# Pooling block, then decayed attention over prompt and paged cache

A Trainium2 kernel in raw Bass, and a series of changes to it. Each change is traced through the code, then its result is given.

A first block of engine programs runs the pooling layer over `NG` groups of weight chunks, and a second block, `attend`, runs the attention over the prompt and over the paged cache of each sample. In `attend` the sync engine loads K and V pages, the tensor engine forms scores, transposes and value products, the scalar engine takes exponentials and evacuates PSUM, and the vector engine takes maxima, normalises and combines. Sample values for one batch accumulate in `ps_b[:, 0:256]`; the vector engine's `sample_out` multiplies them into `o_raw` and reduces that into `o_n`, and the pool queue stores `o_n` to `o_smp`, from which `os_tm` is later loaded. The sample exponentials and values run one batch behind the prompt part, so `sample_out(b)` belongs to rows `b * NQ - NQ`, and b = `NB` is handled after the loops. Ordering between engines and DMAs inside a block is by semaphores counted by hand.

## The inputs

The reference program's inputs, by name, type and shape:

~~~text
x_prompt: float32 [1, 1024, 1024]
x_sample: float32 [8, 4, 1024]
state_pool: float32 [1, 8, 15, 2048]
cache_k: float32 [1, 320, 128, 16, 64]
cache_v: float32 [1, 320, 128, 16, 64]
cache_logf: float32 [1, 320, 128, 16]
page_table: int32 [8, 32]
norm_g: float32 [2, 1024]
w_in_pool: float32 [1, 1024, 4096]
pool_mix: float32 [1, 4, 512, 512]
pool_scale: float32 [1, 2048]
w_out_pool: float32 [1, 2048, 1024]
w_in_attn: float32 [1, 1024, 4112]
b_forget: float32 [1, 16]
w_out_attn: float32 [1, 1024, 1024]
final_norm: float32 [1024]
~~~

## The kernel

This version passes the check below. Parts that the changes do not touch are left out, as marked.

~~~python
from contextlib import ExitStack
import numpy as np
import concourse.bass as bass
from concourse import mybir
F32 = mybir.dt.float32
F32R = mybir.dt.float32r
BF16 = mybir.dt.bfloat16
I32 = mybir.dt.int32
ALU = mybir.AluOpType
ACT = mybir.ActivationFunctionType
AX = mybir.AxisListType.X
P = 128
DM = 1024
SEQ = 1024
NB, NQ = 8, 4
TS = NB * NQ
PW = 2048
WINDOWS = (2, 4, 8, 16)
NG = len(WINDOWS)
CTX = 15
NH, HD = 16, 64
PAGES, PAGE = 32, 128
PAST = PAGES * PAGE
KT8 = DM // P
TT = SEQ // P
EPS = 1e-6
NEG = -1e30
AUG = HD + 2
QSCALE = HD ** -0.5
PAD = 16
SEG = CTX + NQ
U_S = PAD + SEQ
UW = U_S + NB * SEG
GC = CTX + TS
C_ID, C_SUM4, C_SEL = 0, 128, 160
C_MQ, C_NEG, C_TRI = 288, 544, 800
C_CAUS, C_INV, C_HM = 928, 1056, 1072
C_END = 1076
QBLOCKS = (0, 7, 1, 6, 2, 5, 3, 4)
# ... lines 40 to 59 left out
CHUNKS = [("u", 0), ("u", 1), ("u", 2), ("u", 3), ("z", 0), ("m", 0), ("z", 1), ("m", 1), ("z", 2),
          ("o", 0), ("o", 1), ("m", 2), ("z", 3), ("m", 3), ("o", 2), ("o", 3)]
NCH = len(CHUNKS)
C_L0 = NG * NCH
CR_W = 2
# ... lines 65 to 67 left out
def before(kinds, n):
    return sum(CHUNKS[i][0] in kinds for i in range(n))
def build(nc, x_prompt, x_sample, state_pool, cache_k, cache_v, cache_logf, page_table, norm_g,
# ... lines 71 to 74 left out
    def internal(name, shape):
        return nc.dram_tensor(name, shape, F32, kind="Internal").ap()
# ... lines 77 to 81 left out
    with ExitStack() as ctx:
        base = (nc.sbuf_base + 63) // 64 * 64
        at = [base]
        def place(name, shape, dt=F32, where=None):
            n = int(np.prod(shape[1:])) * (2 if dt == BF16 else 4)
            off = at[0] if where is None else where
            if where is None:
                at[0] = off + (n + 31) // 32 * 32
            return nc.alloc_sbuf_tensor_at(name, list(shape), dt, offset=off)
        def sem(name):
            return ctx.enter_context(nc.semaphore(name))
# ... lines 93 to 134 left out
        def big_at(n):
            return big + 4 * n
# ... lines 137 to 141 left out
        AT_PO, AT_Y, AT_U = 22528, 30720, 34816
# ... lines 143 to 149 left out
        AT_X = AT_U + 3 * UW + 48
# ... lines 151 to 162 left out
        LW = SEQ + TS
# ... lines 164 to 176 left out
        KR, VR = 8, 8
# ... lines 178 to 194 left out
        ps_a = ctx.enter_context(nc.psum_tensor("ps_a", [P, 1024], F32))
        ps_b = ctx.enter_context(nc.psum_tensor("ps_b", [P, 1024], F32))
        b4, b5, b6, b7 = (ctx.enter_context(nc.psum_tensor(f"b{i}", [P, 512], F32)) for i in range(4, 8))
# ... lines 198 to 203 left out
        pool_free, go_free, pool_held = sem("pool_free"), sem("go_free"), sem("pool_held")
        smp_used, tile_done, pe_b7, pe_o = sem("smp_used"), sem("tile_done"), sem("pe_b7"), sem("pe_o")
        pe_nt, pe_nts, pe_tm, pe_tail = sem("pe_nt"), sem("pe_nts"), sem("pe_tm"), sem("pe_tail")
        act_hi, act_px, act_b7, act_u, act_z = (sem(n) for n in ("act_hi", "act_px", "act_b7", "act_u", "act_z"))
        act_ss, act_sq, act_nt, act_t, act_lf = (sem(n) for n in ("act_ss", "act_sq", "act_nt", "act_t", "act_lf"))
        dve_c, dve_lo, dve_px, dve_pool = sem("dve_c"), sem("dve_lo"), sem("dve_px"), sem("dve_pool")
        dve_m, dve_mf, dve_o, dve_xt = sem("dve_m"), sem("dve_mf"), sem("dve_o"), sem("dve_xt")
        dve_var, dve_xn, dve_nt, dve_nts = sem("dve_var"), sem("dve_xn"), sem("dve_nt"), sem("dve_nts")
        dve_dec = sem("dve_dec")
        dve_lf, dve_tm, dve_tot, dve_tail = sem("dve_lf"), sem("dve_tm"), sem("dve_tot"), sem("dve_tail")
        dve_cst, dve_wf = sem("dve_cst"), sem("dve_wf")
        PX_L0, B7_L0 = NG * 12, NG * B7
        N_SMALL = 16 * 6
        def tile_ps(parity):
            return ps_b if parity else ps_a
        dense = nc.Block()
        block = dense.__enter__()
        @block.sync
        def _(sp):
# ... lines 223 to 225 left out
            with sp.Fori(0, NG) as g:
# ... lines 227 to 229 left out
                for n, (kind, i) in enumerate(CHUNKS):
# ... lines 231 to 233 left out
                    if kind in "uz":
                        col = g * 512 + ((PW if kind == "z" else 0) + 128 * i)
                        sp.dma_start(dst[:, :].rearrange("p (k n) -> p k n", n=P),
                                     w_in_pool[0].rearrange("(k p) c -> p k c", p=P)[:, :, bass.ds(col, P)])\
                          .then_inc(ld_w[n % 2], 16)
                    elif kind == "m":
                        sp.dma_start(dst[:, 0:512].rearrange("p (c n) -> p c n", n=P),
                                     pool_mix[0, bass.ds(g, 1), :, 128 * i:128 * i + 128]
                                     .rearrange("o (c p) n -> p (o c) n", p=P)).then_inc(ld_w[n % 2], 16)
                    else:
                        row = g * 512 + 256 * (i // 2)
                        half = i % 2
# ... lines 246 to 274 left out
        def hold(pool):
            pool.sem_inc(pool_held, 1)
        @block.gpsimd
        def _(pool):
            pool.sem_inc(go_free, 1)
            pool.sem_inc(pool_free, 1)
            pool.dma_start(pool_sample[0, :, 0:CTX - NQ, :], state_pool[0, :, NQ:CTX, :]).then_inc(st_pool, 16)
            with pool.Fori(0, NG) as g:
# ... lines 283 to 287 left out
                pool.wait_ge(st_pool, g * 32 + 48)
                pool.sem_inc(go_free, 1)
            def stores(f):
                pool.wait_ge(act_t, f * 4 + 3)
# ... lines 292 to 309 left out
                pool.wait_ge(st_tm, f * 32 + 32)
                pool.sem_inc(pool_free, 1)
            stores(0)
            pool.wait_ge(dve_lf, 6)
# ... lines 314 to 325 left out
        def _(act):
# ... lines 327 to 331 left out
            act.dma_start(idx[:, :], page_table.rearrange("(t b) g -> (b g) t", t=2), allow_slow_non_contiguous=True).then_inc(ld_small, 16)
            act.sem_inc(act_px, 1)
            act.sem_inc(act_b7, 1)
            act.sem_inc(act_z, 1)
            act.sem_inc(act_t, 1)
            act.wait_ge(ld_small, N_SMALL)
            def norm(n):
                act.wait_ge(dve_cst, 1)
                if n == 0:
                    act.wait_ge(ld_x, 48)
                else:
                    act.wait_ge(dve_o, 2 + NG * 32)
                for i in range(TT):
# ... lines 345 to 355 left out
            def hi(c, slot, raw, width=1024):
                act.wait_ge(tile_done, c + 1)
                nc.scalar.copy(w_hi[slot][:, 0:width], raw[:, 0:width]).then_inc(act_hi, 1)
            def px(smp):
                act.wait_ge(smp_used, smp)
                nc.scalar.copy(px_sb[:, :], b6[:, 0:P]).then_inc(act_px, 1)
            def group(g, last):
                act.wait_ge(pe_b7, g * B7 + (B7 + 1))
                nc.scalar.copy(st_t[:, :, :].rearrange("p i r -> p (i r)"), b7[:, 0:480]).then_inc(act_b7, 1)
                for n, (kind, i) in enumerate(CHUNKS):
                    if kind != "o":
                        px(g * NCH + (n + 1 + CR_W))
                    if n < NCH - 1:
                        act.wait_ge(ld_w[(n + 1) % 2], g * (8 * 16) + 16 * ((n + 1) // 2 + 1))
                        hi(g * NCH + (n + 1), (n + 1) % 2, w_raw[(n + 1) % 2], 512 if CHUNKS[n + 1][0] == "m" else 1024)
                    elif not last:
                        act.wait_ge(ld_w[0], g * (8 * 16) + (8 * 16 + 16))
# ... lines 373 to 422 left out
            def proj(f, last):
                for n in range(4):
# ... lines 425 to 444 left out
                    elif n == 2:
# ... lines 446 to 449 left out
                        nc.scalar.copy(ks_tm[:, bass.ds(f * P, P)], b7[0:TS, 0:P]).then_inc(act_b7, 1)
                    else:
                        act.wait_ge(spill, 16)
                        act.wait_ge(dve_xn, 18)
# ... lines 454 to 464 left out
        def _(pe):
            pe.sem_inc(smp_used, CR_W)
            pe.sem_inc(tile_done, CR_W)
            pe.sem_inc(pe_b7, B7)
            pe.wait_ge(dve_cst, 1)
            def norm(n):
# ... lines 471 to 487 left out
            def three(ps, pairs):
                last = len(pairs) - 1
                for j, (ah, al, bh, bl) in enumerate(pairs):
                    nc.tensor.matmul(ps, ah, bh, start=j == 0, stop=False)
                    nc.tensor.matmul(ps, ah, bl, start=False, stop=False)
                    mm = nc.tensor.matmul(ps, al, bh, start=False, stop=j == last)
                return mm
            def sample_tile(raw, acts, nk):
                for k in range(nk):
                    q = k % 4
                    mm = nc.tensor.matmul(b6[32 * q:32 * q + TS, 0:P], acts[:, k, :], raw[:, P * k:P * k + P],
                                          start=k < 4, stop=k >= nk - 4, tile_position=(0, 32 * q))
                mm.then_inc(smp_used, 1)
            def prompt_tile(ps, slot, hi, lo, nk):
                for half in range(2):
                    c = slice(512 * half, 512 * half + 512)
                    mm = three(ps[:, c], [(w_hi[slot][:, P * k:P * k + P], w_lo[slot][:, P * k:P * k + P],
                                           hi[:, k, c], lo[:, k, c]) for k in range(nk)])
                mm.then_inc(tile_done, 1)
            def add_parts():
                nc.tensor.matmul(b7[:, 0:TS], px_sb[:, :], sum4, start=True, stop=True).then_inc(pe_b7, 1)
            norm(0)
            with pe.Fori(0, NG) as g:
# ... lines 511 to 516 left out
                for n, (kind, i) in enumerate(CHUNKS):
# ... lines 518 to 525 left out
                    elif kind == "o":
# ... lines 527 to 530 left out
                        mm.then_inc(smp_used, 1)
                    else:
                        sample_tile(raw, h_s, KT8)
                    pe.wait_ge(dve_lo, g * NCH + (n + 1 + CR_W))
                    if kind == "o":
                        for u in range(TT):
                            pe.wait_ge(dve_o, g * 32 + (8 * i + u + 1))
                            r = slice(P * u, P * u + P)
                            mm = three(out_b[u % 2][:, :], [(y_hi[:, k, r], y_lo[:, k, r],
                                                             w_hi[slot][:, 512 * k:512 * k + 512],
                                                             w_lo[slot][:, 512 * k:512 * k + 512]) for k in range(2)])
                            mm.then_inc(pe_o if u < TT - 1 else tile_done, 1)
                        continue
                    free = {0: (act_z, 1), 1: (dve_mf, 1), 2: (act_u, 1), 3: (act_u, 2), 4: (act_u, 3),
# ... lines 545 to 549 left out
                    if kind == "m":
                        prompt_tile(tile_ps(t % 2), slot, po_hi, po_lo, 4)
                    else:
                        prompt_tile(tile_ps(t % 2), slot, h_hi, h_lo, KT8)
                    if (kind, i) == ("z", 0):
# ... lines 555 to 567 left out
            with pe.Fori(0, KT8) as f:
                for n in range(4):
# ... lines 570 to 579 left out
                    if n < 2:
                        continue
                    src, src_s = (k_st, ks_st) if n == 2 else (v_st, vs_st)
                    pe.wait_ge(act_t, f * 4 + (n + 2))
                    for j in range(2):
# ... lines 585 to 602 left out
        def _(dve):
            chain = [0]
            def link(ins):
                chain[0] += 1
                ins.then_inc(dve_c, 1)
                dve.wait_ge(dve_c, chain[0])
            V = nc.vector
            for s_, n_ in ((dve_lo, CR_W), (dve_px, 1), (dve_pool, 1), (dve_m, 1), (dve_mf, 1), (dve_o, 2), (dve_tm, 2)):
                dve.sem_inc(s_, n_)
            dve.wait_ge(ld_small, N_SMALL)
            V.memset(ss[:, :], 1.0)
# ... lines 614 to 641 left out
            def lo(c, slot, raw, width=1024):
                dve.wait_ge(act_hi, c + 1)
                V.tensor_tensor(w_lo[slot][:, 0:width], raw[:, 0:width], w_hi[slot][:, 0:width].bitcast(F32),
                                ALU.subtract).then_inc(dve_lo, 1)
            def pool_tile(g, i):
# ... lines 647 to 650 left out
                while d < w:
                    link(V.tensor_tensor(nxt[:, first:UW], cur[:, first:UW], cur[:, first - d:UW - d], ALU.add))
                    cur, nxt = nxt, (t2 if nxt is t1 else t1)
                    d *= 2
                    first += d
# ... lines 656 to 662 left out
                link(V.tensor_tensor(po_lo[:, i, :], nxt[:, PAD:U_S], po_hi[:, i, :].bitcast(F32), ALU.subtract))
                dve.sem_inc(dve_pool, 1)
            def mix_tile(g, n, d):
                dve.wait_ge(tile_done, NCH * g + n + 1 + CR_W)
# ... lines 667 to 675 left out
            def out_piece(g, n, j):
                c = NCH * g + n
                half = slice(512 * (j % 2), 512 * (j % 2) + 512)
                dve.wait_ge(smp_used, c + 1 + CR_W)
                V.tensor_tensor(x_s[:, half], x_s[:, half], b6[0:64, :], ALU.add).then_inc(dve_px, 1)
                for u in range(TT):
                    if u < TT - 1:
                        dve.wait_ge(pe_o, (4 * g + j) * (TT - 1) + u + 1)
                    else:
                        dve.wait_ge(tile_done, c + 1 + CR_W)
                    V.tensor_tensor(x_p[:, u, half], x_p[:, u, half], out_b[u % 2][:, :], ALU.add).then_inc(dve_o, 1)
            norm(0)
            lo(0, 0, w_raw[0])
            for g in range(NG):
                for n, (kind, i) in enumerate(CHUNKS):
                    if n < NCH - 1 or g < NG - 1:
                        nxt = CHUNKS[(n + 1) % NCH][0]
                        lo(NCH * g + n + 1, (n + 1) % 2, w_raw[(n + 1) % 2], 512 if nxt == "m" else 1024)
                    if kind == "u":
                        pool_tile(g, i)
# ... lines 696 to 704 left out
            A, B, C, D, M = lf
            def log_forget_start():
                dve.wait_ge(act_t, 2)
                dve.wait_ge(act_b7, 1 + B7_L0 + 1)
                V.scalar_tensor_tensor(B[:, :], A[:, :], -1.0, A[:, :], ALU.mult, ALU.max).then_inc(dve_lf, 1)
                dve.wait_ge(act_lf, 1)
                link(V.tensor_scalar(C[:, :], B[:, :], 1.0, None, ALU.add))
                link(V.tensor_scalar(D[:, :], C[:, :], -1.0, None, ALU.add))
                link(V.tensor_scalar(M[:, :], D[:, :], 0.0, None, ALU.is_equal))
                V.tensor_tensor(D[:, :], D[:, :], M[:, :], ALU.add).then_inc(dve_lf, 1)
            def log_forget():
# ... lines 716 to 730 left out
                for q in range(1, NQ):
                    link(V.tensor_tensor(run[:, :, q], run[:, :, q - 1], new[:, :, q], ALU.add))
                dve.sem_inc(dve_lf, 1)
            def page_sums(t):
                dve.wait_ge(ld_lp[t], 16)
                by_head = lp[:, :].rearrange("p (k h) -> p k h", h=NH)
                for h in range(NH):
                    last = V.tensor_tensor_scan(pfx[t][:, h, :], ones[:, :], by_head[:, :, h], 0.0, ALU.mult, ALU.add)
                link(last)
                V.tensor_copy(tot[:, t, :], pfx[t][:, :, PAGE - 1]).then_inc(dve_tot, 1)
# ... lines 741 to 772 left out
        SLOTS = 8
        HALF = 2 * PAGE
# ... lines 775 to 777 left out
        def t2_uses(prompt, sample):
            uses = []
            for s in range(SLOTS):
                if sample:
                    uses.append(("s", s))
                    if s == SLOTS - 1:
                        uses.append(("n", s))
                if prompt:
                    for h in range(2):
                        uses += [(h, s, f) for f in range((QBLOCKS[s] + 4) // 4)]
            return uses
        T2_FIRST, T2_BOTH, T2_LAST = t2_uses(True, False), t2_uses(True, True), t2_uses(False, True)
        def t2_at(b, key):
            if isinstance(b, int) and b == 0:
                return T2_FIRST.index(key)
            if isinstance(b, int) and b == NB:
                return len(T2_FIRST) + (NB - 1) * len(T2_BOTH) + T2_LAST.index(key)
            return b * len(T2_BOTH) + (len(T2_FIRST) - len(T2_BOTH) + T2_BOTH.index(key))
        def past(eng, semaphore, n):
            if not isinstance(n, int) or n > 0:
                eng.wait_ge(semaphore, n)
        k_full = [sem(f"k_full{r}") for r in range(KR)]
        v_full = [sem(f"v_full{r}") for r in range(VR)]
        ld_qk, ld_v, ld_os, ld_fn, st_o, st_y, o_free = (
            sem(n) for n in ("ld_qk", "ld_v", "ld_os", "ld_fn", "st_o", "st_y", "o_free"))
        ld_d = [sem("ld_d0"), sem("ld_d1")]
        ld_x1 = [sem(f"ld_x1_{i}") for i in range(3)]
        pe_s, pe_kt, pe_t2, pe_qk, pe_new = (sem(n) for n in ("pe_s", "pe_kt", "pe_t2", "pe_qk", "pe_new"))
        pe_pvp, pe_pv, pe_vo, pe_y, pe_sm = (sem(n) for n in ("pe_pvp", "pe_pv", "pe_vo", "pe_y", "pe_sm"))
        act_kt, act_p, act_t2, act_e, act_y, act_r = (
            sem(n) for n in ("act_kt", "act_p", "act_t2", "act_e", "act_y", "act_r"))
        dve_kt, dve_mx, dve_pn, dve_s, dve_op = (sem(n) for n in ("dve_kt", "dve_mx", "dve_pn", "dve_s", "dve_op"))
        dve_q, dve_nm, dve_ov, dve_d0, dve_y = (sem(n) for n in ("dve_q", "dve_nm", "dve_ov", "dve_d0", "dve_y"))
        dve_v, dve_n, dve_sm, dve_ca, dve_cv, dve_ce = (
            sem(n) for n in ("dve_v", "dve_n", "dve_sm", "dve_ca", "dve_cv", "dve_ce"))
        with nc.Block() as attend:
            @attend.sync
            def _(sp):
                def k_page(b, p):
                    page = sp.value_load(pt_sb[0:1, bass.ds(b * PAGES + p, 1)], min_val=0, max_val=n_phys - 1)
                    past(sp, pe_kt, b * 64 + 4 * (p // 2 - 3))
                    sp.dma_start(k_pg[:, p % KR, :], cache_k[0, bass.ds(page, 1)].rearrange("o k h d -> (o k) (h d)"))\
                      .then_inc(k_full[p % KR], 16)
                def v_page(b, p):
                    page = sp.value_load(pt_sb[0:1, bass.ds(b * PAGES + (p - PAGES), 1)], min_val=0, max_val=n_phys - 1)
                    sp.wait_ge(pe_pv, b * PAGES + (p - PAGES + 1))
                    sp.dma_start(v_pg[:, p % VR, :], cache_v[0, bass.ds(page, 1)].rearrange("o k h d -> (o k) (h d)"))\
                      .then_inc(v_full[p % VR], 16)
# ... lines 826 to 831 left out
                for p in range(PAGES):
                    v_page(NB, p)
                    if p < KT8:
                        if p == 0:
                            sp.wait_ge(pe_kt, NB * 64)
                        sp.dma_start(w_o[:, p, :], w_out_attn[0, P * p:P * p + P, :]).then_inc(k_full[p], 16)
                sp.wait_ge(st_y, 16 * (TT + 1))
            @attend.gpsimd
            def _(pool):
                def decay_half(b, half):
                    c = slice(half * (PAST // 2), (half + 1) * (PAST // 2))
                    for j in range(4):
                        src = decay[bass.ds(b, 1), 4 * j:4 * j + 4, c].rearrange("o h c -> (o h) c")
                        pool.dma_start(d_sb[32 * j:32 * j + 16, c],
                                       src.unsqueeze(1).to_broadcast([4, NQ, PAST // 2])).then_inc(ld_d[half], 16)
                def qk_pair(b):
                    for src, dst in ((q_aug, qa), (k_aug, ka)):
                        pool.dma_start(dst[:, :, :], src[bass.ds(b * 2, 2), :, :].rearrange("h d t -> d h t"))\
                            .then_inc(ld_qk, 16)
                def v_pair(b):
                    pool.dma_start(v_pr[:, :, :], v_prompt[0, 0].rearrange("(t p) h d -> p t (h d)", p=P)
                                   [:, :, bass.ds(b * P, P)]).then_inc(ld_v, 16)
                def following(b):
                    pool.wait_ge(dve_s, b * 9 + 4)
                    hold(pool)
                    decay_half(b + 1, 0)
                    pool.wait_ge(pe_s, b * 16 + 16)
                    hold(pool)
                    qk_pair(b + 1)
                    pool.wait_ge(pe_pvp, b * 16 + 16)
                    hold(pool)
                    v_pair(b + 1)
                    pool.wait_ge(dve_s, b * 9 + 8)
                    hold(pool)
                    decay_half(b + 1, 1)
                def sample_out(b):
                    pool.wait_ge(dve_ov, b + 1)
                    hold(pool)
                    for j in range(4):
                        pool.dma_start(o_smp[bass.ds(b * NQ - NQ, NQ), 256 * j:256 * j + 256]
                                       .rearrange("q (h d) -> h q d", d=HD),
                                       o_n[32 * j:32 * j + 16, :]).then_inc(st_o, 16)
                    pool.wait_ge(st_o, b * 64)
                    pool.sem_inc(o_free, 1)
                pool.sem_inc(o_free, 1)
                qk_pair(0)
                v_pair(0)
                pool.wait_ge(dve_d0, 1)
                decay_half(0, 0)
                decay_half(0, 1)
                following(0)
                with pool.Fori(1, NB - 1) as b:
                    following(b)
                    sample_out(b)
                pool.wait_ge(pe_s, NB * 16)
                pool.dma_start(fn_b[:, :], final_norm.unsqueeze(0).to_broadcast([P, DM])).then_inc(ld_fn, 16)
                pool.wait_ge(pe_new, NB)
                for i in range(3):
                    pool.dma_start(x1_t[i][:, :], x1_scr[P * i:P * i + P, :]).then_inc(ld_x1[i], 16)
                sample_out(NB - 1)
                for i in range(TT):
                    if i == 5:
                        sample_out(NB)
                        pool.wait_ge(st_o, 64 * NB)
                        pool.dma_start(os_tm[:, :], o_smp[:, :]).then_inc(ld_os, 16)
                    pool.wait_ge(dve_n, i + 1)
                    pool.dma_start(y_prompt[0, P * i:P * i + P, :], x1_t[i % 3][:, :]).then_inc(st_y, 16)
                    if i + 3 < TT:
                        pool.wait_ge(st_y, 16 * (i + 1))
                        r = P * (i + 3)
                        pool.dma_start(x1_t[i % 3][:, :], x1_scr[r:r + P, :]).then_inc(ld_x1[i % 3], 16)
                pool.wait_ge(dve_n, TT + 1)
                pool.dma_start(y_sample.rearrange("b q d -> (b q) d"), xs_c[:, :]).then_inc(st_y, 16)
            @attend.tensor
            def _(pe):
                def scores(b, s, h):
                    qb = QBLOCKS[s]
                    if s == 0 and h == 0:
                        pe.wait_ge(ld_qk, b * 32 + 32)
                    past(pe, act_p, b * 16 + (2 * s + h))
                    for c in range(0, qb + 1, 4):
# ... lines 913 to 944 left out
                def new_scores(b):
                    pe.wait_ge(dve_kt, b * 32 + 32)
                    for pr in range(KT8):
                        r = 32 * (pr // 2)
                        mm = nc.tensor.matmul(b5[r:r + 32, 0:TS], q_bd[:, pr, :], k_s[:, pr, :],
                                              start=pr % 2 == 0, stop=pr % 2 == 1, tile_position=(0, r))
                    mm.then_inc(pe_new, 1)
                def prompt_turn(b, s, h):
                    pe.wait_ge(dve_pn, b * 16 + (2 * s + h + 1))
                    for f in range((QBLOCKS[s] + 4) // 4):
                        past(pe, act_t2, t2_at(b, (h, s, f)))
                        for i in range(min(4, QBLOCKS[s] + 1 - 4 * f)):
                            c = P * (4 * f + i)
                            mm = nc.tensor.transpose(b6[:, P * i:P * i + P], p_p[:, h, c:c + P], ident)
                        mm.then_inc(pe_t2, 1)
                def prompt_values(b, s, h):
                    if s == 0 and h == 0:
                        pe.wait_ge(ld_v, b * 16 + 16)
                    if h == 0:
                        past(pe, dve_op, b * SLOTS + s)
                    qb = QBLOCKS[s]
                    pe.wait_ge(act_t2, t2_at(b, (h, s, qb // 4)) + 1)
                    r = HD * h
                    for k in range(qb + 1):
                        mm = nc.tensor.matmul(ps_b[r:r + HD, 512:512 + P], v_pr[:, k, r:r + HD], pt_p[:, k, :],
                                              start=k == 0, stop=k == qb, tile_position=(0, r))
                    mm.then_inc(pe_pvp, 1)
                def sample_turn(b, s):
                    pe.wait_ge(act_e, b * 9 + (s + 1 - 9))
                    past(pe, act_t2, t2_at(b, ("s", s)))
                    for i in range(4):
                        c = PAGE * (4 * s + i)
                        mm = nc.tensor.transpose(b6[:, P * i:P * i + P], s_sb[:, c:c + PAGE], ident)
                    mm.then_inc(pe_t2, 1)
                    if s == SLOTS - 1:
                        pe.wait_ge(act_e, b * 9)
                        pe.wait_ge(act_t2, t2_at(b, ("n", s)))
                        nc.tensor.transpose(b6[0:TS, 0:P], s_sb[:, PAST:PAST + TS], ident).then_inc(pe_t2, 1)
                def sample_values(b, s):
                    pe.wait_ge(act_t2, t2_at(b, ("n" if s == SLOTS - 1 else "s", s)) + 1)
                    if s == 0:
                        pe.wait_ge(dve_ov, b)
                    for i in range(4):
                        p = 4 * s + i
                        pe.wait_ge(v_full[p % VR], b * 64 + (16 * (p // VR + 1) - 64))
                        for j in range(4):
                            mm = nc.tensor.matmul(ps_b[32 * j:32 * j + 32, 0:256], pt_s[:, i, 32 * j:32 * j + 32],
                                                  v_pg[:, p % VR, 256 * j:256 * j + 256],
                                                  start=p == 0, stop=False, tile_position=(0, 32 * j))
                        mm.then_inc(pe_pv, 1)
                    if s == SLOTS - 1:
                        for j in range(4):
                            mm = nc.tensor.matmul(ps_b[32 * j:32 * j + 32, 0:256], pt_n[:, 32 * j:32 * j + 32],
                                                  vs_tm[:, 256 * j:256 * j + 256],
                                                  start=False, stop=True, tile_position=(0, 32 * j))
                        mm.then_inc(pe_vo, 1)
                def batch(b, sample):
                    for s in range(SLOTS):
                        scores(b, s, 0)
                        k_turn(b, s, 0)
                        if sample:
                            sample_turn(b, s)
                        scores(b, s, 1)
                        k_turn(b, s, 1)
                        sample_scores(b, s, 0)
                        prompt_turn(b, s, 0)
                        if sample:
                            sample_values(b, s)
                        prompt_values(b, s, 0)
                        prompt_turn(b, s, 1)
                        sample_scores(b, s, 1)
                        if s == SLOTS - 1:
                            new_scores(b)
                        prompt_values(b, s, 1)
                pe.sem_inc(pe_pv, VR)
                batch(0, False)
                with pe.Fori(1, NB) as b:
                    batch(b, True)
                for i in range(TT):
# ... lines 1024 to 1027 left out
                    if i == 0:
                        pe.wait_ge(dve_op, NB * SLOTS)
                    else:
                        pe.wait_ge(dve_y, i)
                    for k in range(KT8):
                        if i == 0:
                            pe.wait_ge(k_full[k], 64 * NB + 16)
                        for half in range(2):
                            c = slice(512 * half, 512 * half + 512)
                            mm = nc.tensor.matmul(ps_a[:, c], z_t[:, k, P * i:P * i + P], w_o[:, k, c],
                                                  start=k == 0, stop=k == KT8 - 1)
                    mm.then_inc(pe_y, 1)
                    if i == 5:
                        pe.wait_ge(ld_os, 16)
                        for k in range(KT8):
                            mm = nc.tensor.transpose(b4[:, TS * k:TS * k + TS], os_tm[:, P * k:P * k + P],
                                                     con[0:TS, C_ID:C_ID + TS])
                        mm.then_inc(pe_sm, 1)
                    if i == 6:
                        pe.wait_ge(dve_sm, 1)
                        pe.wait_ge(dve_ov, NB + 1)
                        for half in range(2):
                            c = slice(512 * half, 512 * half + 512)
                            for k in range(KT8):
                                r = 32 * (k % 4)
                                mm = nc.tensor.matmul(ps_b[r:r + TS, c], h_s[:, k, :], w_o[:, k, c],
                                                      start=k < 4, stop=k >= 4, tile_position=(0, r))
                        mm.then_inc(pe_sm, 1)
                pe.wait_ge(dve_sm, 2)
                for half in range(2):
                    c = slice(512 * half, 512 * half + 512)
                    mm = nc.tensor.matmul(ps_b[0:TS, c], sum4, sm_p[:, c], start=True, stop=True)
                mm.then_inc(pe_sm, 1)
            @attend.scalar
            def _(act):
                def k_evac(b, s, h, m):
                    act.wait_ge(pe_kt, b * 64 + (8 * s + 4 * h + m + 1))
                    past(act, pe_qk, b * 16 + (2 * s + h - 1))
                    nc.scalar.copy(kt[h][:, 2 * m:2 * m + 2, :].rearrange("p a k -> p (a k)"), b4[:, :]).then_inc(act_kt, 1)
                def prompt_exp(b, s, h):
                    act.wait_ge(dve_mx, b * 16 + (2 * s + h + 1))
                    n = P * (QBLOCKS[s] + 1)
                    nc.scalar.activation(p_p[:, h, 0:n], ps_a[:, 0:n], ACT.Exp, bias=pp_nm[:, h:h + 1],
                                         accum_out=pp_l[:, h:h + 1]).then_inc(act_p, 1)
                def prompt_evac(b, s, h):
                    for f in range((QBLOCKS[s] + 4) // 4):
                        n = min(4, QBLOCKS[s] + 1 - 4 * f)
                        act.wait_ge(pe_t2, t2_at(b, (h, s, f)) + 1)
                        past(act, pe_pvp, b * 16 + (2 * s + h))
                        nc.scalar.copy(pt_p[:, 4 * f:4 * f + n, :].rearrange("p t q -> p (t q)"), b6[:, 0:P * n])\
                            .then_inc(act_t2, 1)
                def sample_exp(b, s):
                    act.wait_ge(dve_nm, b)
                    c = slice(512 * s, 512 * s + 512)
                    nc.scalar.activation(s_sb[:, c], s_sb[:, c], ACT.Exp, bias=st_nm[:, :],
                                         accum_out=st_sum[:, s:s + 1]).then_inc(act_e, 1)
                    if s == SLOTS - 1:
                        nc.scalar.activation(s_sb[:, PAST:PAST + TS], s_sb[:, PAST:PAST + TS], ACT.Exp, bias=st_nm[:, :],
                                             accum_out=st_sum[:, 8:9]).then_inc(act_e, 1)
                def sample_evac(b, s):
                    act.wait_ge(pe_t2, t2_at(b, ("s", s)) + 1)
                    act.wait_ge(pe_pv, b * PAGES + (4 * s - PAGES + VR))
                    nc.scalar.copy(pt_s[:, :, :].rearrange("p t q -> p (t q)"), b6[:, :]).then_inc(act_t2, 1)
                    if s == SLOTS - 1:
                        act.wait_ge(pe_t2, t2_at(b, ("n", s)) + 1)
                        nc.scalar.copy(pt_n[:, :], b6[0:TS, 0:P]).then_inc(act_t2, 1)
                def batch(b, sample):
                    for s in range(SLOTS):
                        if sample:
                            sample_exp(b, s)
                        k_evac(b, s, 0, 0)
                        k_evac(b, s, 0, 2)
                        prompt_exp(b, s, 0)
                        if sample:
                            sample_evac(b, s)
                        k_evac(b, s, 1, 0)
                        k_evac(b, s, 1, 2)
                        prompt_exp(b, s, 1)
                        prompt_evac(b, s, 0)
                        prompt_evac(b, s, 1)
# ... lines 1108 to 1110 left out
                def final_norm_row(i, src, rows):
                    act.wait_ge(dve_y, i + 1)
                    nc.scalar.activation(jk2[0:rows, :], src, ACT.Square, accum_out=ss[0:rows, i:i + 1]).then_inc(act_y, 1)
                    act.wait_ge(dve_v, i + 1)
                    nc.scalar.activation(ss[0:rows, i:i + 1], ss[0:rows, i:i + 1], ACT.Sqrt).then_inc(act_r, 1)
# ... lines 1116 to 1123 left out
            def _(dve):
                V = nc.vector
                N_CA, N_CV = 17, 4
                def k_evac(b, s, h, m):
                    dve.wait_ge(pe_kt, b * 64 + (8 * s + 4 * h + m + 1))
                    past(dve, pe_qk, b * 16 + (2 * s + h - 1))
                    V.tensor_copy(kt[h][:, 2 * m:2 * m + 2, :].rearrange("p a k -> p (a k)"), b5[:, :]).then_inc(dve_kt, 1)
                def prompt_max(b, s, h):
                    dve.wait_ge(pe_s, b * 16 + (2 * s + h + 1))
                    V.tensor_reduce(pp_nm[:, h:h + 1], ps_a[:, 0:P * (QBLOCKS[s] + 1)], AX, ALU.max, negate=True)\
                        .then_inc(dve_mx, 1)
                def prompt_norm(b, s, h):
                    dve.wait_ge(act_p, b * 16 + (2 * s + h + 1))
                    V.reciprocal(pp_r[:, h:h + 1], pp_l[:, h:h + 1]).then_inc(dve_ca, 1)
                    dve.wait_ge(dve_ca, b * N_CA + (2 * s + h + 1))
                    n = P * (QBLOCKS[s] + 1)
                    V.tensor_scalar(p_p[:, h, 0:n], p_p[:, h, 0:n], pp_r[:, h:h + 1], None, ALU.mult).then_inc(dve_pn, 1)
                def queries(b):
                    past(dve, pe_new, b)
                    for par in range(2):
                        for hh in range(2):
                            c = 8 * par + NQ * hh
                            last = V.tensor_copy(q_bd[64 * hh:64 * hh + 64, par::2, c:c + NQ],
                                                 q_s[64 * hh:64 * hh + 64, par::2, bass.ds(b * NQ, NQ)])
                    last.then_inc(dve_q, 1)
                def sample_scores(b, s):
                    dve.wait_ge(pe_qk, b * 16 + (2 * s + 2))
                    if s % 4 == 0:
                        dve.wait_ge(ld_d[s // 4], b * 64 + 64)
                    c = slice(512 * s, 512 * s + 512)
                    V.scalar_tensor_tensor(s_sb[:, c], b7[:, :], cq[:, bass.ds(b, 1)], d_sb[:, c], ALU.add, ALU.add)\
                        .then_inc(dve_s, 1)
                    dve.wait_ge(dve_s, b * 9 + (s + 1))
                    V.tensor_reduce(st_max[:, s:s + 1], s_sb[:, c], AX, ALU.max)
                def new_scores(b):
                    dve.wait_ge(pe_new, b + 1)
                    V.scalar_tensor_tensor(s_sb[:, PAST:PAST + TS], b5[:, 0:TS], cq[:, bass.ds(b, 1)],
                                           d_new[:, bass.ds(b, 1), :].rearrange("p o t -> p (o t)"), ALU.add, ALU.add)\
                        .then_inc(dve_s, 1)
                    dve.wait_ge(dve_s, b * 9 + 9)
                    V.tensor_reduce(st_max[:, 8:9], s_sb[:, PAST:PAST + TS], AX, ALU.max).then_inc(dve_ca, 1)
                    dve.wait_ge(dve_ca, b * N_CA + N_CA)
                def gate(b, s):
                    dve.wait_ge(pe_pvp, b * 16 + (2 * s + 2))
                    r = P * QBLOCKS[s]
                    z = z_t[:, bass.ds(b, 1), r:r + P].rearrange("p o t -> p (o t)")
                    V.tensor_tensor(z, z, ps_b[:, 512:512 + P], ALU.mult).then_inc(dve_op, 1)
                def sum_exp(b):
                    dve.wait_ge(act_e, b * 9)
                    V.tensor_reduce(st_l[:, 0:1], st_sum[:, :], AX, ALU.add).then_inc(dve_cv, 1)
                def sample_out(b):
                    dve.wait_ge(dve_cv, b * N_CV + (1 - N_CV))
                    V.reciprocal(st_l[:, 1:2], st_l[:, 0:1]).then_inc(dve_cv, 1)
                    dve.wait_ge(dve_cv, b * N_CV + (2 - N_CV))
                    V.tensor_scalar(hm_l[:, :], con[:, C_HM:C_HM + 4], st_l[:, 1:2], None, ALU.mult).then_inc(dve_cv, 1)
                    dve.wait_ge(dve_cv, b * N_CV + (3 - N_CV))
                    dve.wait_ge(pe_vo, b)
                    V.tensor_tensor(o_raw[:, :, :], ps_b[:, 0:256].rearrange("p (h d) -> p h d", d=HD),
                                    hm_l[:, :].unsqueeze(2).to_broadcast([P, 4, HD]), ALU.mult).then_inc(dve_cv, 1)
                    dve.wait_ge(dve_cv, b * N_CV)
                    dve.wait_ge(o_free, b)
                    V.tensor_reduce(o_n[:, :], o_raw[:, :, :].rearrange("p h d -> p d h"), AX, ALU.add).then_inc(dve_ov, 1)
                def batch(b, sample):
                    queries(b)
                    for s in range(SLOTS):
                        prompt_max(b, s, 0)
                        k_evac(b, s, 0, 1)
                        k_evac(b, s, 0, 3)
                        prompt_norm(b, s, 0)
                        prompt_max(b, s, 1)
                        k_evac(b, s, 1, 1)
                        k_evac(b, s, 1, 3)
                        prompt_norm(b, s, 1)
                        sample_scores(b, s)
                        if s == SLOTS - 1:
                            new_scores(b)
                            if sample:
                                sum_exp(b)
                            V.tensor_reduce(st_nm[:, :], st_max[:, :], AX, ALU.max, negate=True).then_inc(dve_nm, 1)
                        gate(b, s)
                    if sample:
                        sample_out(b)
                dve.sem_inc(dve_ov, 1)
                V.memset(d_sb[:, :], 0.0).then_inc(dve_d0, 1)
                batch(0, False)
                with dve.Fori(1, NB) as b:
                    batch(b, True)
                def final(i, dst, rows):
                    dve.wait_ge(act_y, i + 1)
                    V.tensor_scalar(ss[0:rows, i:i + 1], ss[0:rows, i:i + 1], 1.0 / DM, EPS, ALU.mult, ALU.add)\
                        .then_inc(dve_v, 1)
                    dve.wait_ge(act_r, i + 1)
                    V.reciprocal(ss[0:rows, i:i + 1], ss[0:rows, i:i + 1]).then_inc(dve_ce, 1)
                    dve.wait_ge(dve_ce, i + 1)
                    V.scalar_tensor_tensor(dst, dst, ss[0:rows, i:i + 1], fn_b[0:rows, :], ALU.mult, ALU.mult)\
                        .then_inc(dve_n, 1)
                dve.wait_ge(ld_fn, 16)
                for i in range(TT):
                    dve.wait_ge(pe_y, i + 1)
                    dve.wait_ge(ld_x1[i % 3], 16 * (i // 3 + 1))
                    V.tensor_tensor(x1_t[i % 3][:, :], x1_t[i % 3][:, :], ps_a[:, :], ALU.add).then_inc(dve_y, 1)
# ... lines 1225 to 1241 left out
_INS = ["x_prompt", "x_sample", "state_pool", "cache_k", "cache_v", "cache_logf", "page_table", "norm_g",
        "w_in_pool", "pool_mix", "pool_scale", "w_out_pool", "w_in_attn", "b_forget", "w_out_attn", "final_norm"]
_OUTS = [(1, SEQ, DM), (NB, NQ, DM), (1, 1, CTX, PW), (1, NB, CTX, PW), (1, 1, SEQ, NH, HD), (1, 1, SEQ, NH, HD),
         (1, 1, SEQ, NH), (1, NB, NQ, NH, HD), (1, NB, NQ, NH, HD), (1, NB, NQ, NH)]
def kernel(**inputs):
# ... lines 1247 to 1251 left out
    args = [nc.dram_tensor(n, a.shape, mybir.dt.from_np(a.dtype), kind="ExternalInput").ap()
            for n, a in arrays.items()]
    args += [nc.dram_tensor(f"out_{i}_dram", shape, F32, kind="ExternalOutput").ap()
# ... lines 1255 to 1259 left out
~~~

## The check

Each version is built for the chip and then run in the instruction-level simulator with its race detector on. The run must end, and the outputs must be finite and agree with the reference within bounds. A version can fail by a data race (a PSUM bank conflict among them), a semaphore race, a deadlock, NaN or inf, wrong values, a read of memory that it has not written, or a refusal by the build. The simulator fills memory that was never written with NaN and refuses most reads of bytes that still belong to an earlier tile.

## Change 1, to the kernel above

~~~diff
--- before.py
+++ after.py
@@ -798,8 +798,7 @@
                 eng.wait_ge(semaphore, n)
         k_full = [sem(f"k_full{r}") for r in range(KR)]
         v_full = [sem(f"v_full{r}") for r in range(VR)]
-        ld_qk, ld_v, ld_os, ld_fn, st_o, st_y, o_free = (
-            sem(n) for n in ("ld_qk", "ld_v", "ld_os", "ld_fn", "st_o", "st_y", "o_free"))
+        ld_qk, ld_v, ld_os, ld_fn, st_o, st_y = (sem(n) for n in ("ld_qk", "ld_v", "ld_os", "ld_fn", "st_o", "st_y"))
         ld_d = [sem("ld_d0"), sem("ld_d1")]
         ld_x1 = [sem(f"ld_x1_{i}") for i in range(3)]
         pe_s, pe_kt, pe_t2, pe_qk, pe_new = (sem(n) for n in ("pe_s", "pe_kt", "pe_t2", "pe_qk", "pe_new"))
@@ -865,15 +864,12 @@
                     hold(pool)
                     decay_half(b + 1, 1)
                 def sample_out(b):
-                    pool.wait_ge(dve_ov, b + 1)
+                    pool.wait_ge(dve_ov, b)
                     hold(pool)
                     for j in range(4):
                         pool.dma_start(o_smp[bass.ds(b * NQ - NQ, NQ), 256 * j:256 * j + 256]
                                        .rearrange("q (h d) -> h q d", d=HD),
                                        o_n[32 * j:32 * j + 16, :]).then_inc(st_o, 16)
-                    pool.wait_ge(st_o, b * 64)
-                    pool.sem_inc(o_free, 1)
-                pool.sem_inc(o_free, 1)
                 qk_pair(0)
                 v_pair(0)
                 pool.wait_ge(dve_d0, 1)
@@ -983,7 +979,7 @@
                 def sample_values(b, s):
                     pe.wait_ge(act_t2, t2_at(b, ("n" if s == SLOTS - 1 else "s", s)) + 1)
                     if s == 0:
-                        pe.wait_ge(dve_ov, b)
+                        pe.wait_ge(dve_ov, b - 1)
                     for i in range(4):
                         p = 4 * s + i
                         pe.wait_ge(v_full[p % VR], b * 64 + (16 * (p // VR + 1) - 64))
@@ -1045,7 +1041,7 @@
                         mm.then_inc(pe_sm, 1)
                     if i == 6:
                         pe.wait_ge(dve_sm, 1)
-                        pe.wait_ge(dve_ov, NB + 1)
+                        pe.wait_ge(dve_ov, NB)
                         for half in range(2):
                             c = slice(512 * half, 512 * half + 512)
                             for k in range(KT8):
@@ -1181,7 +1177,7 @@
                     V.tensor_tensor(o_raw[:, :, :], ps_b[:, 0:256].rearrange("p (h d) -> p h d", d=HD),
                                     hm_l[:, :].unsqueeze(2).to_broadcast([P, 4, HD]), ALU.mult).then_inc(dve_cv, 1)
                     dve.wait_ge(dve_cv, b * N_CV)
-                    dve.wait_ge(o_free, b)
+                    dve.wait_ge(st_o, b * 64 - 64)
                     V.tensor_reduce(o_n[:, :], o_raw[:, :, :].rearrange("p h d -> p d h"), AX, ALU.add).then_inc(dve_ov, 1)
                 def batch(b, sample):
                     queries(b)
@@ -1203,7 +1199,6 @@
                         gate(b, s)
                     if sample:
                         sample_out(b)
-                dve.sem_inc(dve_ov, 1)
                 V.memset(d_sb[:, :], 0.0).then_inc(dve_d0, 1)
                 batch(0, False)
                 with dve.Fori(1, NB) as b:
~~~

The change drops `o_free` and the initial increment of `dve_ov`, lowers the three waits on `dve_ov` by one, and has the vector engine wait on `st_o` before it rewrites `o_n`. Two things are to be checked: whether every wait on `dve_ov` still names the `sample_out` it depends on, and whether `st_o` at `b * 64 - 64` proves that all earlier reads of `o_n` have finished.

Only the reduce into `o_n` now raises `dve_ov`, by 1 for each `sample_out`, so it stands at b after `sample_out(b)`. `pool.wait_ge(dve_ov, b)` names the reduce of the same b. `pe.wait_ge(dve_ov, b - 1)` names `sample_out(b - 1)`, the previous reader of `ps_b[:, 0:256]`; at b = 1 it is 0, and no earlier `sample_out` exists. The tail's `NB` names `sample_out(NB)`. Each reduce stands behind `dve.wait_ge(dve_cv, b * N_CV)`, so the multiply that reads `ps_b` has finished by then.

Each pool `sample_out` issues four stores of 16, which is 64. The stores of b need `dve_ov` at b, which the reduce of b supplies, so before that reduce `st_o` can hold no more than 64(b - 1). The vector engine waits for exactly that total. The Trainium skill's page "DMA: Bandwidth & Descriptors" says that the full count means all data landed, so every earlier read of `o_n` is over. The pool queue's own wait on `st_o` in `sample_out` is gone, but the load of `os_tm` still stands behind `pool.wait_ge(st_o, 64 * NB)`.

Verdict: it passes the check.

Result: the version passed the check.

## Change 2, on top of change 1

~~~diff
--- before.py
+++ after.py
@@ -977,7 +977,7 @@
                         pe.wait_ge(act_t2, t2_at(b, ("n", s)))
                         nc.tensor.transpose(b6[0:TS, 0:P], s_sb[:, PAST:PAST + TS], ident).then_inc(pe_t2, 1)
                 def sample_values(b, s):
-                    pe.wait_ge(act_t2, t2_at(b, ("n" if s == SLOTS - 1 else "s", s)) + 1)
+                    pe.wait_ge(act_t2, t2_at(b, ("s", s)) + 1)
                     if s == 0:
                         pe.wait_ge(dve_ov, b - 1)
                     for i in range(4):
@@ -989,6 +989,7 @@
                                                   start=p == 0, stop=False, tile_position=(0, 32 * j))
                         mm.then_inc(pe_pv, 1)
                     if s == SLOTS - 1:
+                        pe.wait_ge(act_t2, t2_at(b, ("n", s)) + 1)
                         for j in range(4):
                             mm = nc.tensor.matmul(ps_b[32 * j:32 * j + 32, 0:256], pt_n[:, 32 * j:32 * j + 32],
                                                   vs_tm[:, 256 * j:256 * j + 256],
~~~

The change makes `sample_values` wait for the `"s"` evacuation at every `s`, and moves the wait for the `"n"` evacuation to just before the matmuls that read `pt_n`. Two things are to be checked: whether the `act_t2` count for `("s", s)` covers the copy into `pt_s` that the page matmuls read, and whether `pt_n` is completely written before the last four matmuls.

`t2_uses` lists `("s", s)`, then `("n", 7)` in the last slot, then that slot's prompt uses; the scalar engine copies in this order and adds 1 to `act_t2` per copy. Prompt uses number 24 a batch, so `T2_BOTH` has 33 entries, with `("s", 7)` at 27 and `("n", 7)` at 28. In the loop the first wait at s = 7 is therefore 33b + 19, the count set by the copy into `pt_s`. An increment attached to an engine instruction fires on its completion, as the Trainium skill's page "PSUM — Partial Sum Buffer" says. The page matmuls read `pt_s` and `v_pg`, not `pt_n`.

One copy writes all of `pt_n[:, :]` and takes `act_t2` to 33b + 20, the moved wait's count, which stands ahead of the four matmuls that read it. That copy waits for the transpose issued earlier by `sample_turn(b, 7)` and for no page matmul of s = 7, so the count always arrives. In `T2_LAST` the two uses are adjacent too, at 7 and 8.

Verdict: it passes the check.

Result: the version passed the check.

## Change 3, to the kernel above

~~~diff
--- before.py
+++ after.py
@@ -865,7 +865,7 @@
                     hold(pool)
                     decay_half(b + 1, 1)
                 def sample_out(b):
-                    pool.wait_ge(dve_ov, b + 1)
+                    pool.wait_ge(dve_ov, b)
                     hold(pool)
                     for j in range(4):
                         pool.dma_start(o_smp[bass.ds(b * NQ - NQ, NQ), 256 * j:256 * j + 256]
~~~

The change lowers by one the `dve_ov` count that the pool queue's `sample_out` waits for before it stores `o_n` to `o_smp`. Two things are to be checked: whether the count `b`, given the initial increment of `dve_ov`, orders these stores after the reduce that writes `o_n` for the same `b`, and whether `os_tm` is loaded only from finished rows of `o_smp`.

`dve.sem_inc(dve_ov, 1)` ahead of the first batch gives 1, and each reduce into `o_n` adds 1, so `dve_ov` is b once `sample_out(b - 1)` ends and b + 1 only after `sample_out(b)`. At b = 1 the new count is met by the initial increment. The last wait ahead of it is `pool.wait_ge(dve_s, b * 9 + 8)` in `following(1)`, count 17, raised by `sample_scores(1, 7)`. The vector engine still has `new_scores`, `sum_exp`, `gate` and `sample_out(1)` to run. On the other side, `dve.wait_ge(o_free, b)` needs 1, which the pool queue's first `pool.sem_inc(o_free, 1)` gives. So neither the four stores reading `o_n[32 * j:32 * j + 16, :]` nor the reduce writing `o_n[:, :]` waits for the other.

The load of `os_tm` follows `pool.wait_ge(st_o, 64 * NB)`, 512, which is 8 times 4 stores of 16. It therefore comes after every store has landed, but those stores carry whatever `o_n` held when they read it.

Verdict: it fails with a data race.

Result: the version failed with a data race.

~~~text
RaceCondition: Single-core race (core 0)
READ(o_n_129) without proper synchronization with prior op WRITE(o_n_129) which is DVE instruction #873, but this READ is only synchronized with DVE instructions through #863. The current op is SDMA packets on SWDGE queue 0 (qPoolDynamic) engines 10,11,12,13 (#96 on engine 0).
Prior Instruction I-10766 : DVE TensorReduce wait:S[o_free]>=R[DVE_DVE___fori_10251_i_snap_10254] out=[dt.float32@o_n_129_set:[[64, 128], [1, 64]]] in=[dt.float32@o_raw_128_set:[[256, 128], [1, 64], [64, 4]]] op=AluOpType.add axis=AxisListType.X  update:S[dve_ov]++1
[cut]
~~~

## Change 4, to the kernel above

~~~diff
--- before.py
+++ after.py
@@ -1045,7 +1045,7 @@
                         mm.then_inc(pe_sm, 1)
                     if i == 6:
                         pe.wait_ge(dve_sm, 1)
-                        pe.wait_ge(dve_ov, NB + 1)
+                        pe.wait_ge(dve_ov, NB)
                         for half in range(2):
                             c = slice(512 * half, 512 * half + 512)
                             for k in range(KT8):
@@ -1181,7 +1181,7 @@
                     V.tensor_tensor(o_raw[:, :, :], ps_b[:, 0:256].rearrange("p (h d) -> p h d", d=HD),
                                     hm_l[:, :].unsqueeze(2).to_broadcast([P, 4, HD]), ALU.mult).then_inc(dve_cv, 1)
                     dve.wait_ge(dve_cv, b * N_CV)
-                    dve.wait_ge(o_free, b)
+                    dve.wait_ge(st_o, b * 64 - 64)
                     V.tensor_reduce(o_n[:, :], o_raw[:, :, :].rearrange("p h d -> p d h"), AX, ALU.add).then_inc(dve_ov, 1)
                 def batch(b, sample):
                     queries(b)
~~~

The change lowers the tensor engine's tail wait on `dve_ov` from `NB + 1` to `NB`, and makes the vector engine wait on `st_o` instead of `o_free` before it writes `o_n`. Two things are to be checked: whether the last `sample_out` has read `ps_b` before the tail matmuls overwrite it, and whether `st_o` at `b * 64 - 64` covers every earlier store from `o_n`.

With the initial increment, `dve_ov` is 8 after `sample_out(7)` and 9 after `sample_out(NB)`, so `pe.wait_ge(dve_ov, NB)` by itself covers only the former. The tensor queue has, however, already passed `pe.wait_ge(ld_os, 16)` at `i == 5`. That count comes from the load of `os_tm`, which the pool queue issues after its `sample_out(NB)`, where `pool.wait_ge(dve_ov, b + 1)` needs 9, and after `pool.wait_ge(st_o, 64 * NB)`. The ninth increment is the reduce of `sample_out(NB)`, placed behind `dve.wait_ge(dve_cv, b * N_CV)`. The multiply that reads `ps_b` is thus complete before the `h_s` matmuls at `i == 6`.

Each pool `sample_out` adds 4 times 16, or 64, to `st_o`. The stores of b need `dve_ov` at b + 1, which only the reduce of b provides, so ahead of that reduce `st_o` can reach at most 64(b - 1). The vector engine waits for all of it, and for 0 at b = 1. Every earlier store from `o_n` has finished when `o_n` is rewritten.

Verdict: it passes the check.

Result: the version passed the check.

## Change 5, on top of change 4

~~~diff
--- before.py
+++ after.py
@@ -1045,7 +1045,7 @@
                         mm.then_inc(pe_sm, 1)
                     if i == 6:
                         pe.wait_ge(dve_sm, 1)
-                        pe.wait_ge(dve_ov, NB)
+                        pe.wait_ge(dve_ov, NB + 1)
                         for half in range(2):
                             c = slice(512 * half, 512 * half + 512)
                             for k in range(KT8):
~~~

The change raises the tensor engine's tail wait on `dve_ov`, ahead of the `h_s` matmuls into `ps_b`, from `NB` back to `NB + 1`. Two things are to be checked: whether `dve_ov` reaches `NB + 1` without depending on work behind this wait, and whether the vector engine's wait on `st_o` keeps `o_n` intact until its earlier stores finish, with `o_free` incremented but no longer waited on.

`dve_ov` gets 1 from `dve.sem_inc(dve_ov, 1)` and 1 from each reduce into `o_n`, so `NB + 1`, 9, is the value after `sample_out(NB)`. At `i == 5` the tensor queue waits for `ld_os` at 16. The pool queue issues that load only after its own `sample_out(NB)`, which waits for `dve_ov` at 9, and after `st_o` reaches 512. Once the tensor queue is past `i == 5`, `dve_ov` already stands at 9, so the wait at `i == 6` needs nothing that lies behind it.

A pool `sample_out` adds 64 to `st_o` by four stores of 16, and those of b are held until `dve_ov` is b + 1, which the reduce of b sets. Before that reduce, `dve.wait_ge(st_o, b * 64 - 64)` therefore asks for the whole total of the stores 1 to b - 1, and only their completion can supply it. `o_n` stays intact until they have read it. The increments of `o_free` merely count up, since its only wait was the one that `st_o` replaced.

Verdict: it passes the check.

Result: the version passed the check.
